# A change to a kernel

A Trainium2 kernel in Tile. Each change is traced through the code before it is run; then its result is given, and at the end why.

## The reference

~~~python
import math
import jax
import jax.numpy as jnp
from jax import lax
import numpy as np
D_MODEL = 1024
BATCH = 1
SEQ = 2048
DEPTH = 1
HEAD_DIM = 64
A_Q_HEADS = 8
A_KV_HEADS = 2
A_WINDOW = 128
B_GROUPS = ((128, 1), (512, 4), (2048, 16))
B_HEADS_PER_GROUP = 8
A_WIDTH = A_Q_HEADS * HEAD_DIM
B_WIDTH = B_HEADS_PER_GROUP * HEAD_DIM
N_BRANCHES = 2
N_BUCKETS = 32
MAX_DISTANCE = 1024
REL_HEADS = A_Q_HEADS + len(B_GROUPS) * B_HEADS_PER_GROUP
PROJ_SIZES = (A_WIDTH, A_KV_HEADS * HEAD_DIM, A_KV_HEADS * HEAD_DIM,
              len(B_GROUPS) * B_WIDTH, len(B_GROUPS) * B_WIDTH, len(B_GROUPS) * B_WIDTH,
              A_WIDTH, B_WIDTH, N_BRANCHES * D_MODEL)
IN_WIDTH = sum(PROJ_SIZES)
EPS = 1e-6
NEG_INF = -1e30
kernel_name = "hybrid_gated_window_dilated_attention_block"
def rms_norm(x, gain):
    xf = x.astype(jnp.float32)
    y = xf * lax.rsqrt(jnp.mean(xf * xf, axis=-1, keepdims=True) + EPS)
    return (y * gain.astype(jnp.float32)).astype(x.dtype)
def t5_bucket(rel):
    half = N_BUCKETS // 2
    max_exact = half // 2
    ret = (rel > 0).astype(jnp.int32) * half
    n = jnp.abs(rel)
    nf = jnp.maximum(n, max_exact).astype(jnp.float32)
    large = max_exact + (jnp.log(nf / max_exact) / math.log(MAX_DISTANCE / max_exact)
                         * (half - max_exact)).astype(jnp.int32)
    large = jnp.minimum(large, half - 1)
    return ret + jnp.where(n < max_exact, n, large)
def banded_attention(q, k, v, half_window, stride, bias_table, sink):
    bsz, L, H, dh = q.shape
    KV = k.shape[2]
    G = H // KV
    blk = half_window
    nb = -(-L // blk)
    Lp = nb * blk
    pad = Lp - L
    qb = jnp.pad(q, ((0, 0), (0, pad), (0, 0), (0, 0))).reshape(bsz, nb, blk, KV, G, dh)
    def windows(t):
        tp = jnp.pad(t, ((0, 0), (blk, blk + pad), (0, 0), (0, 0))).reshape(bsz, nb + 2, blk, KV, dh)
        return jnp.concatenate([tp[:, :-2], tp[:, 1:-1], tp[:, 2:]], axis=2)
    kw = windows(k)
    vw = windows(v)
    scores = jnp.einsum('bnqkgd,bnmkd->bkgnqm', qb, kw).astype(jnp.float32)
    qi = jnp.arange(blk)
    mi = jnp.arange(3 * blk)
    rel = mi[None, :] - blk - qi[:, None]
    bias = bias_table[t5_bucket(rel * stride)]
    bias = bias.transpose(2, 0, 1).reshape(KV, G, 1, blk, 3 * blk).astype(jnp.float32)
    blocks = jnp.arange(nb)[:, None, None] * blk
    qpos = blocks + qi[None, :, None]
    kpos = blocks - blk + mi[None, None, :]
    valid = (kpos >= 0) & (kpos < L) & (jnp.abs(kpos - qpos) <= half_window)
    logits = jnp.where(valid, scores + bias, NEG_INF)
    lse = jax.nn.logsumexp(logits, axis=-1)
    if sink is not None:
        lse = jnp.logaddexp(lse, sink.astype(jnp.float32).reshape(KV, G, 1, 1))
    probs = jnp.exp(logits - lse[..., None])
    out = jnp.einsum('bkgnqm,bnmkd->bnqkgd', probs.astype(v.dtype), vw)
    out = out.reshape(bsz, Lp, H, dh)[:, :L]
    lse = lse.transpose(0, 3, 4, 1, 2).reshape(bsz, Lp, H)[:, :L]
    return out, lse
def dilated_group(q, k, v, window, dilation, bias_table):
    bsz, S, H, dh = q.shape
    L = S // dilation
    def to_sub(t):
        return t.reshape(bsz, L, dilation, H, dh).transpose(0, 2, 1, 3, 4).reshape(bsz * dilation, L, H, dh)
    out, lse = banded_attention(to_sub(q), to_sub(k), to_sub(v), window // (2 * dilation),
                                dilation, bias_table, None)
    out = out.reshape(bsz, dilation, L, H, dh).transpose(0, 2, 1, 3, 4).reshape(bsz, S, H, dh)
    lse = lse.reshape(bsz, dilation, L, H).transpose(0, 2, 1, 3).reshape(bsz, S, H)
    return out, lse
def head_rms_norm(t, gain):
    return rms_norm(t, gain)
def setup_inputs(seed: int = 0) -> dict:
    key = jax.random.key(seed)
    ks = jax.random.split(key, 16)
    f32 = jnp.float32
    x = jax.random.normal(ks[0], (BATCH, SEQ, D_MODEL), f32)
    norm_gain = 1.0 + 0.02 * jax.random.normal(ks[1], (DEPTH, D_MODEL), f32)
    w_in = jax.random.normal(ks[2], (DEPTH, D_MODEL, IN_WIDTH), f32) * D_MODEL ** -0.5
    q_norm_a = 1.0 + 0.02 * jax.random.normal(ks[3], (DEPTH, HEAD_DIM), f32)
    k_norm_a = 1.0 + 0.02 * jax.random.normal(ks[4], (DEPTH, HEAD_DIM), f32)
    q_norm_b = 1.0 + 0.02 * jax.random.normal(ks[5], (DEPTH, HEAD_DIM), f32)
    k_norm_b = 1.0 + 0.02 * jax.random.normal(ks[6], (DEPTH, HEAD_DIM), f32)
    sink_a = 0.5 * jax.random.normal(ks[7], (DEPTH, A_Q_HEADS), f32)
    rel_bias = 0.5 * jax.random.normal(ks[8], (N_BUCKETS, REL_HEADS), f32)
    w_branch_a = jax.random.normal(ks[9], (DEPTH, A_WIDTH, D_MODEL), f32) * A_WIDTH ** -0.5
    w_branch_b = jax.random.normal(ks[10], (DEPTH, B_WIDTH, D_MODEL), f32) * B_WIDTH ** -0.5
    b_merge = 0.1 * jax.random.normal(ks[11], (DEPTH, N_BRANCHES, D_MODEL), f32)
    w_out = jax.random.normal(ks[12], (DEPTH, D_MODEL, D_MODEL), f32) * D_MODEL ** -0.5
    return {"x": x, "norm_gain": norm_gain, "w_in": w_in, "q_norm_a": q_norm_a,
            "k_norm_a": k_norm_a, "q_norm_b": q_norm_b, "k_norm_b": k_norm_b,
            "sink_a": sink_a, "rel_bias": rel_bias, "w_branch_a": w_branch_a,
            "w_branch_b": w_branch_b, "b_merge": b_merge, "w_out": w_out}
def reference(x, norm_gain, w_in, q_norm_a, k_norm_a, q_norm_b, k_norm_b, sink_a,
              rel_bias, w_branch_a, w_branch_b, b_merge, w_out):
    bsz, S, D = x.shape
    n_groups = len(B_GROUPS)
    scale = HEAD_DIM ** -0.5
    split_idx = [int(i) for i in np.cumsum(PROJ_SIZES)[:-1]]
    for layer in range(DEPTH):
        h = rms_norm(x, norm_gain[layer])
        proj = h @ w_in[layer]
        qa, ka, va, qb, kb, vb, ga, gb, mg = jnp.split(proj, split_idx, axis=-1)
        qa = head_rms_norm(qa.reshape(bsz, S, A_Q_HEADS, HEAD_DIM), q_norm_a[layer]) * scale
        ka = head_rms_norm(ka.reshape(bsz, S, A_KV_HEADS, HEAD_DIM), k_norm_a[layer])
        va = va.reshape(bsz, S, A_KV_HEADS, HEAD_DIM)
        ya, _ = banded_attention(qa, ka, va, A_WINDOW, 1, rel_bias[:, :A_Q_HEADS], sink_a[layer])
        ya = ya.reshape(bsz, S, A_WIDTH) * jax.nn.silu(ga)
        qb = head_rms_norm(qb.reshape(bsz, S, n_groups, B_HEADS_PER_GROUP, HEAD_DIM), q_norm_b[layer]) * scale
        kb = head_rms_norm(kb.reshape(bsz, S, n_groups, B_HEADS_PER_GROUP, HEAD_DIM), k_norm_b[layer])
        vb = vb.reshape(bsz, S, n_groups, B_HEADS_PER_GROUP, HEAD_DIM)
        outs = []
        lses = []
        for g, (window, dilation) in enumerate(B_GROUPS):
            c0 = A_Q_HEADS + g * B_HEADS_PER_GROUP
            o, l = dilated_group(qb[:, :, g], kb[:, :, g], vb[:, :, g], window, dilation,
                                 rel_bias[:, c0:c0 + B_HEADS_PER_GROUP])
            outs.append(o)
            lses.append(l)
        alpha = jax.nn.softmax(jnp.stack(lses, axis=0), axis=0)
        yb = jnp.sum(alpha[..., None].astype(x.dtype) * jnp.stack(outs, axis=0), axis=0)
        yb = yb.reshape(bsz, S, B_WIDTH) * jax.nn.silu(gb)
        br_a = ya @ w_branch_a[layer]
        br_b = yb @ w_branch_b[layer]
        gates = jax.nn.sigmoid(mg.reshape(bsz, S, N_BRANCHES, D).astype(jnp.float32)
                               + b_merge[layer].astype(jnp.float32)).astype(x.dtype)
        merged = gates[:, :, 0] * br_a + gates[:, :, 1] * br_b
        x = x + merged @ w_out[layer]
    return x
_drawn_inputs = setup_inputs
def setup_inputs(seed=0):
    import zlib
    import numpy as np
    out = dict(_drawn_inputs(seed))
    spreads = {}
    factors = {'norm_gain': 8.0,
     'q_norm_a': 8.0,
     'k_norm_a': 8.0,
     'q_norm_b': 8.0,
     'k_norm_b': 8.0,
     'sink_a': 8.0,
     'rel_bias': 3.027,
     'b_merge': 8.0}
    for name, (base, spread) in spreads.items():
        noise = np.random.default_rng([zlib.crc32(name.encode()), seed]).standard_normal(out[name].shape)
        drawn = base * np.exp(spread * noise) if base else spread * noise
        out[name] = jnp.asarray(drawn.astype(out[name].dtype))
    for name, factor in factors.items():
        out[name] = (out[name] * factor).astype(out[name].dtype)
    return out
~~~

## The kernel

This version passes the check below. Parts that the changes do not touch are left out, as marked.

~~~python
from contextlib import ExitStack
import heapq
import numpy as np
import concourse.bass as bass
import concourse.tile as tile
from concourse import mybir
from concourse.masks import make_identity
F32 = mybir.dt.float32
F16 = mybir.dt.float16
I32 = mybir.dt.int32
AF = mybir.ActivationFunctionType
OP = mybir.AluOpType
# ... lines 13 to 15 left out
S = 2048
D = 1024
NT = S // 128
NCH = D // 128
# ... lines 20 to 26 left out
SE = S + 256
NG = 12
def unit_order():
    us = [("A", 0, 0)]
    for p in range(4):
# ... lines 32 to 34 left out
        us.append(("B", p, 2))
        us.append(("B", p, 0))
    return us
UNITS = unit_order()
NU = len(UNITS)
NPAIR = 8 * NU
# ... lines 41 to 47 left out
B_MERGE = (-0.037, 0.133, 0.333, 0.507, 0.665, 0.991)
Y_PART = (-0.02, 0.571, 0.797, 0.981, 1.031)
GATE = (-0.062, 0.084, 0.255)
W_STEP = (0.1, 0.6, 1.9, 0.445, 4.186, 0.117, 0.301)
W_MAX = (3.542, 3.596)
# ... lines 53 to 73 stand in the diff
PT_BUFS = 4
N_BIAS_A = 384
N_BIAS_B = 256
def block_kernel(tc, x, w_units, w_gate, w_mrg, w_out, w_bra, w_brk, gain, qkg, sink, bias_a, bias_b, b_merge, out):
    nc = tc.nc
    V = nc.vector
    A = nc.scalar
    G = nc.gpsimd
    T = nc.tensor
    es = ExitStack()
    cst = es.enter_context(tc.tile_pool(name="cst", bufs=1))
    xs = ExitStack()
    xp = xs.enter_context(tc.tile_pool(name="xp", bufs=1, side="right"))
    wps = ExitStack()
    wp = wps.enter_context(tc.tile_pool(name="wp", bufs=2, side="right"))
    sm = es.enter_context(tc.tile_pool(name="sm", bufs=4))
    us = es.enter_context(tc.tile_pool(name="us", bufs=1))
    ubuf = us.tile([128, 192], F32, name="ubuf")
# ... lines 92 to 96 left out
    done = set()
# ... lines 98 to 101 left out
    XH = xp.tile([128, NCH, SE], F16, name="XH")
    XL = xp.tile([128, NCH, SE], F16, name="XL")
    gp2, gi2 = [], []
# ... lines 105 to 116 left out
    wtiles = {}
# ... lines 118 to 120 left out
    def split_tiles(u):
        wfull[u] = [wp.tile([128, 3584], F16, name=f"w{k}") for k in "hl"]
        return [t[:, :3072].rearrange("p (a b) -> p a b", b=384) for t in wfull[u]]
    def w_load(u, parts=(0, 1, 2, 3)):
# ... lines 125 to 131 left out
    def norm_sum(sq, n=4):
        if held[0]:
            return None
        held[0] = held[1]
        ps = norm_bank[0]()
        T.matmul(ps[:, 0:n], lhsT=ones[:], rhs=sq, start=True, stop=True)
        return ps[:, 0:n]
# ... lines 139 to 159 left out
        ps = norm_sum(wtiles[u][3][:])
        if ps is None:
            return False
        wtiles[u][3] = ps
    def w_pow(u):
        raw, wh, wl, ps = wtiles[u]
        s, inv = norm_pow(ps)
        wtiles[u] = [raw, s, inv, wh, wl]
# ... lines 168 to 189 left out
    def rs_guess(a, n):
        y = sm.tile([128, 10], F32, name="rs_y")
        A.activation(y[:, :n], a, AF.Ln)
        A.activation(y[:, :n], y[:, :n], AF.Exp, scale=-0.5)
        return y[:, :n]
    def rs_newton(a, yv, r, n, pool):
        t = sm.tile([128, 10], F32, name="rs_t")
        tv = t[:, :n]
        if pool:
            G.tensor_tensor(tv, yv, yv, OP.mult)
            G.tensor_tensor(tv, tv, a, OP.mult)
            G.tensor_scalar(tv, tv, -0.5, 1.5, OP.mult, OP.add)
            G.tensor_tensor(r, tv, yv, OP.mult)
        else:
            V.tensor_tensor(tv, yv, yv, OP.mult)
            V.scalar_tensor_tensor(tv, tv, -0.5, a, OP.mult, OP.mult)
            V.scalar_tensor_tensor(r, tv, 1.5, yv, OP.add, OP.mult)
# ... lines 207 to 214 left out
    gp = gps.enter_context(tc.tile_pool(name="gp", bufs=1, side="right"))
# ... lines 216 to 222 left out
    def tproj(ps, wh, wl, c0, q, nch=NCH, XHt=XH, XLt=XL, ch0=0):
        for f in tproj_list(ps, wh, wl, c0, q, nch, XHt, XLt, ch0):
            f()
    def tproj_list(ps, wh, wl, c0, q, nch=NCH, XHt=XH, XLt=XL, ch0=0):
        n = 3 * nch
        ts = slice(512 * q, 512 * q + 512)
        out = []
        for ch in range(ch0, ch0 + nch):
            for w, xx in ((wh, XHt), (wh, XLt), (wl, XHt)):
                i = len(out)
                out.append(lambda w=w, xx=xx, ch=ch, i=i: T.matmul(
                    ps[:], lhsT=w[:, ch, c0:c0 + 128], rhs=xx[:, ch, ts], start=(i == 0), stop=(i == n - 1)))
        return out
    gw = {}
    def g_load(c, raw=None):
        if raw is None:
            raw = sp0.tile([128, NCH, 128], F32, name="graw", bufs=2)[:]
        nc.sync.dma_start(out=raw, in_=w_gate[c])
        gw[c] = [raw]
    def g_square(c):
        gh = sp0.tile([128, NCH, 128], F16, name="gh", bufs=2)
        gl = sp0.tile([128, NCH, 128], F16, name="gl", bufs=2)
        sq = sm.tile([128, 1], F32, name="gsq")
# ... lines 246 to 255 stand in the diff
        ih = ucol()
        V.tensor_scalar(ih[:], inv[:], 0.5 / SX, gp2[0][:], OP.mult, OP.mult)
        gw[c] = (gh, gl, ih, raw, s)
    def g_hi(c):
        gh, gl, ih, raw, s = gw[c]
        A.activation(gh[:], raw, AF.Copy, scale=s[:])
    def g_lo(c):
        gh, gl, ih, raw, s = gw[c]
# ... lines 264 to 273 stand in the diff
            th.append(gp.tile([128, 512], F32, name="yo", bufs=3))
            if m is None:
                A.activation(th[0][:], ps[:], AF.Tanh, scale=ih[:])
            else:
                i = 8 * (m % 2) + m // 2
                A.activation(th[0][:], ps[:], AF.Tanh, bias=bmh[:, i:i + 1], scale=ih[:])
        def gate():
            if m is None:
                V.scalar_tensor_tensor(th[0][:], th[0][:], 1.0, ps[:], OP.add, OP.mult)
            else:
                V.tensor_scalar(th[0][:], th[0][:], 1.0, None, OP.add)
        def store():
            d = gtd[c][:] if m is None else mgd[m % 2, m // 2]
            nc.sync.dma_start(out=d[:, 512 * q:512 * q + 512], in_=th[0][:])
            done.add(("gt", c, q))
        return tanh, gate, store
    heap, seq = [], [0]
    def at(t, f, *args):
        seq[0] += 1
        heapq.heappush(heap, (t, seq[0], f, args))
    now = [0.0]
    def until(t):
        while heap and heap[0][0] <= t:
            now[0], _, f, args = heapq.heappop(heap)
            f(*args)
    def chain(steps):
        steps = sorted(steps, key=lambda e: e[0])
        done = [0]
        def go(k):
            if done[0] < k or steps[k][1](*steps[k][2:]) is False:
                at(now[0] + .04, go, k)
            else:
                done[0] = k + 1
        for k, e in enumerate(steps):
            at(e[0], go, k)
    st = ExitStack()
    sp0 = st.enter_context(tc.tile_pool(name="sp0", bufs=1))
# ... lines 311 to 316 left out
    xts, xss, xps = {}, {}, {}
    def x_load(t):
        xts[t] = sp0.tile([128, D], F32, name="xt", bufs=XT_BUFS)
        nc.sync.dma_start(out=xts[t][:], in_=x[128 * t:128 * t + 128, :])
    def small_loads():
        nc.sync.dma_start(out=qg[:], in_=qkg.broadcast_to([128, 4, HD]))
        nc.sync.dma_start(out=snk[:], in_=sink.broadcast_to([128, 8]))
        nc.sync.dma_start(out=bmt[:], in_=b_merge)
# ... lines 325 to 331 stand in the diff
        if t == g[0]:
            xss[g] = [sm.tile([128, 4], F32, name="xss")]
        jk = sp0.tile([128, D], F16, name="jk")
        A.activation(jk[:], xts[t][:], AF.Square, accum_out=xss[g][0][:, t - g[0]:t - g[0] + 1])
# ... lines 336 to 346 stand in the diff
    gb = sp0.tile([128, D], F32, name="gb")
    def gain_load():
        nc.sync.dma_start(out=gb[:], in_=gain.broadcast_to([128, D]))
    def gain_scale():
# ... lines 351 to 357 stand in the diff
        V.tensor_scalar(gi2[0][:], s[:], 2.0 ** -14, None, OP.mult)
    def x_turn(t, h):
        xps[t, h] = ps = s_p.tile([128, 4, 128], F32, name="s")
        for c in range(4):
            cc = 4 * h + c
            T.transpose(ps[:, c, :], xts[t][:, 128 * cc:128 * cc + 128], idf[:])
    def x_hi(t, h):
        A.activation(XH[:, 4 * h:4 * h + 4, 128 * t:128 * t + 128], xps[t, h][:], AF.Copy)
    def x_lo(t, h):
        ts = slice(128 * t, 128 * t + 128)
        V.tensor_tensor(XL[:, 4 * h:4 * h + 4, ts], xps[t, h][:], XH[:, 4 * h:4 * h + 4, ts], OP.subtract)
        done.add(("x", t, h))
    def x_again(t, X):
        G.tensor_copy(X[:, :, S + 128 * t:S + 128 * t + 128], X[:, :, 128 * t:128 * t + 128])
    def head_gain(b):
        g = cst.tile([128, HD], F32, name=f"g{b}")
        V.scalar_tensor_tensor(g[:], qg[:, 2 * b, :], -(HD ** -0.5), qg[:, 2 * b + 1, :], OP.mult, OP.mult)
        m = sm.tile([128, 1], F32, name="gm")
# ... lines 376 to 378 left out
        isig = ucol()
        nsig = ucol()
        V.tensor_scalar(isig[:], i[:], 2.0 ** -8, None, OP.mult)
        V.tensor_scalar(nsig[:], s[:], -(2.0 ** 8), None, OP.mult)
# ... lines 383 to 445 stand in the diff
    wk = main.enter_context(tc.tile_pool(name="wk", bufs=2, reuse_waits="tile"))
    bp = main.enter_context(tc.tile_pool(name="bp", bufs=1, reuse_waits="tile"))
    def xclass(X, g, r):
        return X[:].rearrange("p c (j d) -> p c d j", d=DIL[g])[:, :, r, :]
    class Unit:
        def __init__(self, u):
            self.kind, self.idx, self.g = UNITS[u]
            self.u = u
            assert ("w", u) in done
            self.wh, self.wl = wtiles[u][3:5]
            if self.kind == "A":
                self.nq, self.nk, self.nv = 4, 1, 1
                self.d, self.n = 1, NT
            else:
                self.nq, self.nk, self.nv = 2, 2, 2
                self.d = DIL[self.g]
                self.n = S // self.d // 128
            self.br = 0 if self.kind == "A" else 1
            self.shift = self.kind == "B" and self.n > 1
            self.v, self.kq, self.t, self.done = {}, {}, {}, {}
            if self.kind == "A" or self.g == 0:
                self.nm = us.tile([128, NT, self.nq], F32, name=f"nm{self.kind}", bufs=2)
# ... lines 468 to 477 left out
        def bias_load(self):
            big = self.u % 2 == 0
# ... lines 480 to 491 left out
    class Pair:
        def __init__(self, un, subsets):
            self.un, self.subsets = un, subsets
            self.nh = un.nq + un.nk
            self.ps, self.vt = {}, {}
        def matmuls(self, i):
# ... lines 498 to 500 left out
            for a, b, aligned in ((0, 128, True), (128, 384, False)) if un.shift else ((0, 384, True),):
                h, lo = subset(0, un.g, r, c, aligned), subset(1, un.g, r, c, aligned)
# ... lines 503 to 563 left out
        def hi(self):
            n = 2 * self.nh
            self.q = self.rw[:, :n * HD].rearrange("p (s h e) -> p s h e", s=2, e=HD)
            A.activation(self.sp[:, :, :self.nh, 0, :], self.q, AF.Copy)
        def lo(self):
            sp, nh = self.sp, self.nh
            V.tensor_tensor(sp[:, :, :nh, 1, :], self.q, sp[:, :, :nh, 0, :], OP.subtract)
# ... lines 571 to 656 left out
        def hi(self):
            n = 2 * len(self.segs)
            self.sp = wk.tile([128, 1536], F16, name="p2", bufs=3)[:, :256 * n]
            A.activation(self.sp[:, :128 * n], self.pr, AF.Copy, scale=PSC)
        def lo(self):
            n = 2 * len(self.segs)
            V.scalar_tensor_tensor(self.sp[:, 128 * n:], self.pr, PSC, self.sp[:, :128 * n], OP.mult, OP.subtract)
# ... lines 664 to 710 left out
        def __init__(self, chunk, q, y):
            self.chunk, self.q, self.y = chunk, q, y
# ... lines 713 to 832 left out
        A.activation(v, v, AF.Square, accum_out=psq[:, 2 * k + half:2 * k + half + 1])
# ... lines 834 to 847 left out
        ps = pj_p.tile([128, 512], F32, name="pj")
# ... lines 849 to 854 left out
        steps = [(t + W_STEP[i], w_load, u + 1, (2 * i, 2 * i + 1)) for i in range(2)]
# ... lines 856 to 873 left out
    while t < NPAIR or heap or any(k >= t for k in fill):
        u, j = divmod(t, 8)
        steps = [(f, args) for f, *args in fill.pop(t, [])]
        if u < NU:
# ... lines 878 to 886 left out
            new = [(r, b) for r, c in subs for b in ([c - 1] if c else []) + ([c] if c == un.n - 1 else [])]
            items = [Item(un, r, b, h0) for r, b in new for h0 in ((0, 2) if un.kind == "A" else (0,))]
# ... lines 889 to 897 left out
        pos = t
        for share, f, i, args in streams:
            until(pos)
            if args is None:
                mm, after = f(i), ()
            else:
                mm, after = f(*args)
            for k, m in enumerate(mm):
                until(pos + share * k / len(mm))
                m()
            pos += share
            for k, a in enumerate(after):
                at(pos + GATE[k], a)
        until(t + .999)
        t += 1
    main.close()
    gps.close()
    PROD = (("A11", 0), ("S1", 2), ("A12", 1), ("S2", 0), ("S4", 2), ("S3", 0), ("A22", 0))
    MM, MM1 = 2.59, 1.335
    tl = ExitStack()
    ps_p = tl.enter_context(tc.tile_pool(name="fps", bufs=8, space=PSUM, reuse_waits="tile"))
    held[1] = False
    norm_bank[0] = lambda: ps_p.tile([128, 512], F32, name="fps")
    tp = tl.enter_context(tc.tile_pool(name="tp", bufs=6, reuse_waits="tile"))
# ... lines 922 to 930 stand in the diff
        return tp.tile([128, 512], F32, name="r2", bufs=3)
# ... lines 932 to 938 stand in the diff
    ysg, yig, msc, bnd, i_o = (ucol() for _ in range(5))
    def y_scale():
        m = sm.tile([128, 1], F32, name="ym")
        V.tensor_reduce(m[:], ymx[:, 8:32], AX.X, OP.max)
        V.tensor_tensor(m[:], m[:], m[:], OP.mult)
        return m
    def y_scales(ps):
        s, _ = norm_pow(ps)
# ... lines 947 to 955 left out
    def s_build(q, ch):
        a, b = slice(512 * q, 512 * q + 512), slice(1024 + 512 * q, 1536 + 512 * q)
        h11, l11, h12, l12 = XH[:, ch, a], XL[:, ch, a], XH[:, 4 + ch, a], XL[:, 4 + ch, a]
        h21, l21, h22, l22 = XH[:, ch, b], XL[:, ch, b], XH[:, 4 + ch, b], XL[:, 4 + ch, b]
        r = {}
# ... lines 961 to 983 stand in the diff
        if f[0] == "S":
            return (SH, SL)[lo][q][:, SJ[f], ch, :]
        c, t0 = ch + 4 * (f != "A11"), 512 * q + 1024 * (f == "A22")
        return X[:, c, t0:t0 + 512]
    def w_sums(b11, b12, b21, b22, like, tile):
        t = [like(tile()), b12] + [like(tile()) for _ in range(2)]
        def f1():
            V.tensor_tensor(t[0], b12, b11, OP.subtract)
        def f2():
            V.tensor_tensor(t[1], b22, b12, OP.subtract)
        def f3():
            V.tensor_tensor(t[2], t[1], b11, OP.add)
        def f4():
            V.tensor_tensor(t[3], b21, t[2], OP.subtract)
        return (b11, t[0], b21, t[2], b22, t[1], t[3]), (f1, f2, f3, f4)
    def forms(srcs, hi, lo, scale, i):
        A.activation(hi(i), srcs[i], AF.Copy, scale=scale)
    def w_ready(dc, b, n):
        u = NU + dc
        def square(i):
            raw = wtiles[u][0]
            if i == 0:
                wtiles[u].append(sm.tile([128, 4], F32, name="wsq"))
            A.activation(t2()[:].rearrange("p (c n) -> p c n", c=2), raw[:, 2 * i:2 * i + 2, :256], AF.Square,
                         accum_out=wtiles[u][1][:, i:i + 1])
        def total():
            wtiles[u].append(norm_sum(wtiles[u][1][:]))
        def power():
            raw, _, ps = wtiles[u]
            s, inv = norm_pow(ps)
            wtiles[u] = [raw, s, inv]
            wtiles[u, "im"] = im = ucol()
            V.tensor_scalar(im[:], inv[:], 0.5 / SX, gp2[0][:], OP.mult, OP.mult)
        at(b, w_load, u)
        for i in range(4):
            at(b + 6.8 + 1.3 * i, square, i)
        at(n, total)
        at(n + .6, power)
    def s_prep(dc, b):
        u = NU + dc
# ... lines 1024 to 1030 stand in the diff
                                lambda t: t[:].rearrange("p (c n) -> p c n", c=4), t4)
            wtiles[u, "forms"] = wh, wl
            r.extend((s, srcs, sums, wh, wl))
        def hi(i):
            s, srcs, _, wh, _ = r
            A.activation(wh[:, i], srcs[i], AF.Copy, scale=s[:])
        def lo(i):
            s, srcs, _, wh, wl = r
            V.scalar_tensor_tensor(wl[:, i], srcs[i], s[:], wh[:, i], OP.mult, OP.subtract)
# ... lines 1040 to 1042 left out
        for k, i in enumerate((0, 1, 2, 3, 4, 5, 6)):
            at(b + .3 + WS * k, hi, i)
            at(b + 1.1 + WS * k, lo, i)
    def std_prep(dc, b):
        u = NU + dc
        def part(i, k):
            if (u, "n") not in wtiles:
                wtiles[u, "n"] = 1
                wtiles[u] += split_tiles(u)
            (w_hi, w_lo)[k](u, i)
        for i in range(4):
            at(b + 1.2 * i, part, i, 0)
            at(b + 1.0 + 1.2 * i, part, i, 1)
# ... lines 1056 to 1061 left out
    class Std:
        def __init__(self, dc, k, q):
            self.dc, self.k, self.q, self.n, self.mm_us = dc, k, q, 1, 5.18
        def mm(self, i):
            w = wtiles[NU + self.dc]
            self.ps = bank()
            return tproj_list(self.ps, w[3], w[4], 128 * self.k, self.q)
        def after(self, i):
            t = t2()
            m_gate(t[:], self.ps[:], self.dc, self.k, std_im(self.dc), 512 * self.q, .2)
    class Seven:
        def mm(self, i):
# ... lines 1074 to 1077 left out
        def after(self, i):
# ... lines 1079 to 1096 left out
        def sum(self, j, b):
            r = self.r[j]
            self.add(r, b)
            self.out(j, r, 1.0)
        def scale(self):
            return 1.0
        def add(self, r, b):
            at(now[0] + .2, lambda: V.tensor_tensor(r[:], b[:], r[:], OP.add))
    class GateS(Seven):
        n, mm_us = 7, MM
        def __init__(self, dc, q):
            self.dc, self.q, self.b, self.r = dc, q, {}, {}
# ... lines 1109 to 1125 left out
    class SiluS(GateS):
        def __init__(self, g, q):
            super().__init__(8 + g, q)
            self.c0 = 2 + 2 * g
            self.y = {}
# ... lines 1131 to 1140 left out
        def add(self, r, b):
            at(now[0] + .2, lambda: V.scalar_tensor_tensor(r[:], b[:], self.scale(), r[:], OP.mult, OP.add))
        def silu(self, src, n, t0, d, own):
            im = wtiles[NU + self.dc, "im"]
            c, k = self.c0 + n, 4 * (self.c0 + n) + t0 // 512
            y, th = self.y[n, t0], t2()
# ... lines 1147 to 1165 left out
    pos = [0.0]
    def emit(g, i):
        until(pos[0])
        mm = g.mm(i)
        us = g.mm_us
# ... lines 1171 to 1178 left out
    def late():
        if pending:
            emit(*pending.pop(0))
    def run(g):
        emit(g, 0)
        if g.n == 1:
            late()
            return
        emit(g, 1)
        late()
        emit(g, 2)
        emit(g, 3)
        late()
        emit(g, 4)
        pending.extend(((g, 5), (g, 6)))
    def run_g(g):
        emit(g, 0)
        late()
        if g.n == 1:
            return
        for i in range(1, 6):
            emit(g, i)
        pending.append((g, 6))
    def flush():
        while pending:
            pos[0] += .3
# ... lines 1205 to 1228 stand in the diff
    at(first + GR * Y_AT + 5, lambda: y_scales(ym[1]))
    wbd = dr.tile([2, 2, 128, 7168], F16, name="wbd")
    wod = dr.tile([128, 7, 2, 4, 512], F16, name="wod")
    def piece(j, m, b):
        raw, r = [], []
        k, c = divmod(j, 2)
        sc = sb if j < 4 else so
        def tile():
            return t3p.tile([128, 256], F32, name="pc", bufs=7)
        def load():
            for h in range(2):
                for n in range(2):
                    t = tile()
                    cs = slice(512 * n + 256 * m, 512 * n + 256 * m + 256)
                    src = w_brk[k, h, c, :, cs] if j < 4 else w_out[n, :, 4 * h + j - 4, 256 * m:256 * m + 256]
                    nc.sync.dma_start(out=t[:], in_=src)
                    raw.append(t[:])
# ... lines 1246 to 1254 left out
        def hi(i):
            A.activation(place(0, i), r[0][0][i], AF.Copy, scale=sc[:])
        def lo(i):
            V.scalar_tensor_tensor(place(1, i), r[0][0][i], sc[:], place(0, i), OP.mult, OP.subtract)
# ... lines 1259 to 1262 left out
        for i in range(7):
            at(b + .9 + PS * i, hi, i)
            at(b + 1.9 + PS * i, lo, i)
        for a, e in ((0, 4), (4, 7)):
            for x in range(2):
                at(b + 1.9 + PS * (e - 1) + 1.0 + .1 * x, store, x, a, e)
    for j in range(16):
        piece(j // 2, j % 2, first + 2 * GR * P_AT[j][0] + P_AT[j][1])
    WB = [None, None]
    def wbf(k, x):
        return WB[k][x][:, :7168].rearrange("p (f c m n) -> p f c m n", f=7, c=2, m=4)
    def wb_load(k):
        if WB[k] is None:
            WB[k] = [big(x) for x in "hl"]
# ... lines 1277 to 1297 stand in the diff
    def y_build(s, k, b, b0=None):
        r = {}
        def load():
            r[0] = y = [WB[k][h][:, 7168:].bitcast(F32).rearrange("p (c t) -> p c t", c=4) for h in range(2)]
            for h in range(2):
                t0 = 128 * s + 1024 * h
                nc.sync.dma_start(out=y[h], in_=ytd[4 * k:4 * k + 4, :, t0:t0 + 128].rearrange("c p t -> p c t"))
        def sums(n):
            if n == 0:
                y = r[0]
                a11, a12, a21, a22 = y[0][:, 0:2], y[0][:, 2:4], y[1][:, 0:2], y[1][:, 2:4]
                u, v = (t2()[:].rearrange("p (s c n) -> p s c n", s=2, c=2) for _ in range(2))
                r[1] = (a11, u[:, 0], a12, u[:, 1], v[:, 1], v[:, 0], a22)
                r[2] = ((u[:, 0], a21, a22, OP.add), (u[:, 1], u[:, 0], a11, OP.subtract),
                        (v[:, 1], a12, u[:, 1], OP.subtract), (v[:, 0], a11, a21, OP.subtract))
            o, a, b, op = r[2][n]
            V.tensor_tensor(o, a, b, op)
        def hi(i):
            yf[s, k, i] = f = yp.tile([128, 2, 2, 128], F16, name=f"y{k}")
            A.activation(f[:, 0], r[1][i], AF.Copy, scale=ysg[:])
        def lo(i):
            f = yf[s, k, i]
            V.scalar_tensor_tensor(f[:, 1], r[1][i], ysg[:], f[:, 0], OP.mult, OP.subtract)
        at(b if b0 is None else b0, load)
        for n in range(4):
            at(b + Y_S + .4 * n, sums, n)
        for n, i in enumerate((0, 1, 2, 3, 4, 5, 6)):
            at(b + Y_S + .9 + .7 * n, hi, i)
            at(b + Y_S + 1.7 + .7 * n, lo, i)
    y_build(0, 0, pos[0])
    y_build(0, 1, pos[0] + 8.0, pos[0] + .01)
# ... lines 1329 to 1338 stand in the diff
    xs.close()
    rt = ExitStack()
    rp = rt.enter_context(tc.tile_pool(name="rp", bufs=1, side="right", reuse_waits="tile"))
    WO = rp.tile([128, 7, 2, 4, 512], F16, name="WO")
    def wo_load(i):
        nc.sync.dma_start(out=WO[:, i], in_=wod[:, i])
    def g_tiles(s, k):
        for h in range(2):
            for d in range(2):
                gt[s, k, h, d] = t = rp.tile([128, 4, 128], F32, name="g", bufs=16)
                t0 = 128 * s + 1024 * h
                nc.sync.dma_start(out=t[:], in_=mgd[k, 4 * d:4 * d + 4, :, t0:t0 + 128].rearrange("c p t -> p c t"))
    class Branch(Seven):
        n, mm_us = 7, MM1
        def __init__(self, s, k):
            self.s, self.k, self.b, self.r = s, k, {}, {}
# ... lines 1355 to 1382 left out
    def m_build(s, b):
# ... lines 1384 to 1393 left out
        def hi(i):
            mf[s, i] = f = rp.tile([128, 2, 4, 128], F16, name="mf", bufs=8)
            A.activation(f[:, 0], r[1][i], AF.Copy, scale=msc[:])
        def lo(i):
            f = mf[s, i]
            V.scalar_tensor_tensor(f[:, 1], r[1][i], msc[:], f[:, 0], OP.mult, OP.subtract)
# ... lines 1400 to 1407 left out
        def __init__(self, s):
            self.s, self.b, self.r, self.x = s, {}, {}, {}
# ... lines 1410 to 1498 left out
    w_mrg = np.stack([
        _rows(np.concatenate([w[:, 6400 + 128 * c:6528 + 128 * c], w[:, 7424 + 128 * c:7552 + 128 * c]], axis=1))
        for c in range(8)] + [_rows(w[:, 5632 + 256 * c:5888 + 256 * c]) for c in range(3)])
# ... lines 1502 to 1518 left out
    arrays, args = {}, []
# ... lines 1520 to 1528 left out
~~~

## The check

Each version is built for the chip and then run in the instruction-level simulator with its race detector on. The run must end, and the outputs must be finite and agree with the reference within bounds. A version can fail by a data race, a semaphore race, a deadlock, NaN or inf, wrong values, a read of memory that it has not written, or a refusal by the build. The simulator fills memory that was never written with NaN and refuses most reads of bytes that still belong to an earlier tile. Tile gives a tile its slot at its first write; tiles of one tag take their slots in the order in which the code first writes them, while other ready work may be reordered; a deadlock over slots is found when the kernel is built.

## Change 1, to the kernel above

~~~diff
--- before.py
+++ after.py
@@ -53,21 +53,25 @@
 G_PREP = (5.907,)
 N_PREP = (5.948, 6.756, 7.277)
 Y_MAX = (0.02, 0.445, 0.485)
-S_AT = (0.2, 44.0)
-R8, PS, Y_AT, WS, WF = {3: 4.0}, 1.2, 11.3, 2.0, .3
-P_AT = ((0, 24.0), (1, 8.0), (1, 18.0), (1, 28.0), (2, 20.0), (3, 8.0), (3, 18.0), (3, 28.0), (4, 20.0),
-        (5, 8.0), (5, 18.0), (5, 28.0), (6, 2.0), (6, 12.0), (6, 22.0), (6, 32.0))
+S_AT, S_P, S_G = (0.2, 32.0), (7.6, 9.5), 3.5
+R8, PS, Y_AT, WS, WF = {}, 1.2, 14.3, 2.0, .3
+W_AT, WB_AT = {3: (.5, 14.0), 2: (31.0, 46.0)}, 16.3
+P_AT = ((2, 20.0), (3, 4.0), (3, 13.0), (3, 22.0), (3, 31.0), (4, 20.0), (5, 4.0), (5, 13.0), (5, 22.0), (5, 31.0),
+        (6, 20.0), (7, -2.0), (7, 7.0), (7, 16.0), (7, 25.0), (7, 34.0))
 Y_S = 4.0
 M_AT = {0: (1.0, (5.0, 6.6, 8.2, 9.8, 11.4, 13.0, 14.6)), 1: (1.0, (6.5, 8.7, 10.9, 13.1, 15.3, 17.5, 19.7)),
         7: (.7, (3.5, 5.4, 7.3, 9.2, 11.1, 13.5, 26.4))}
-X_SQ = (5.098, 1.401, 9.651, 2.051)
-X_CH = (9.3, 2.65, 1.024, 0.955, 1.155, 1.305)
-X_ST = (1.3, 0.179)
-X_G = (7.5, 15.282, 45.87)
-X_GP = (2.1, 5.694, 7.094, 7.694, 8.894, 10.194)
-X_GS = 6.5
-X_W = (14.0, 38.0, 48.0, 1.1, 4.8, 5.2, 6.3, 0.6, 50.255)
-X_TH = (0.8, 2.173, 3.5)
+X_LD = ("g", 0, 1, 2, 3, "w0", 4, 5, "w1", 6, 7, 8, 9, 10, 11, 12, 13, "u")
+X_RK = (-35, 21, 20, -9)
+X_TR = 0.6
+X_NR = (-34, -92, 28)
+X_XR = (7, -126, 40, 10)
+X_GR = (29, 49)
+X_TWO = (0, 1, 2, 2)
+X_GF = (6.6, 15.2)
+X_TH = (45, 46, 85, 86, 125, 126, 165, 166)
+X_US = dict(look=0.25, land=4.3, next=1.45, late=.12, sq=1.14, st=.17, ln=.2, nw=.75, sc=1.24, tr=.8, hi=.5, lo=.62, gs=2.1, pw=1.3,
+            gh=1.06, gl=1.26, mm=.217, th=.6, gt=.63, us=.83, uh=.75, ul=.82, ag=1.0, tl=1.3)
 XT_BUFS = 14
 KQ_BUFS = 6
 VT_BUFS = 10
@@ -246,10 +250,7 @@
         A.activation(gh[:], gw[c][0], AF.Square, accum_out=sq[:])
         gw[c] += [gh, gl, sq]
     def g_sum(c):
-        ps = norm_sum(gw[c][3][:], 1)
-        if ps is None:
-            return False
-        gw[c][3] = ps
+        gw[c][3] = norm_sum(gw[c][3][:], 1)
     def g_pow(c):
         raw, gh, gl, ps = gw[c]
         s, inv = norm_pow(ps)
@@ -264,10 +265,16 @@
         V.scalar_tensor_tensor(gl[:], raw, s[:], gh[:], OP.mult, OP.subtract)
         done.add(("g", c))
     def g_step(c, q):
-        assert ("g", c) in done
         gh, gl, ih = gw[c][:3]
         ps = pj_p.tile([128, 512], F32, name="pj")
-        return tproj_list(ps, gh, gl, 0, q), gate_steps(ps, c, q, ih, None)
+        ts = slice(512 * q, 512 * q + 512)
+        out = []
+        for w, xx in ((gh, XH), (gh, XL), (gl, XH)):
+            for ch in range(NCH):
+                i = len(out)
+                out.append(lambda w=w, xx=xx, ch=ch, i=i: T.matmul(
+                    ps[:], lhsT=w[:, ch, :], rhs=xx[:, ch, ts], start=(i == 0), stop=(i == 23)))
+        return out, gate_steps(ps, c, q, ih, None)
     def gate_steps(ps, c, q, ih, m):
         th = []
         def tanh():
@@ -325,7 +332,7 @@
     def small_scales():
         V.tensor_scalar(nsnk[:], snk[:], -1.0, None, OP.mult)
         V.tensor_scalar(bmh[:], bmt[:], 0.5, None, OP.mult)
-    groups = {0: (0, 1), 1: (0, 1), 2: (2, 3), 3: (2, 3)}
+    groups = {t: tuple(i for i in range(4) if X_TWO[i] == X_TWO[t]) for t in range(4)}
     groups.update((t, tuple(range(t - t % 4, t - t % 4 + 4))) for t in range(4, NT))
     def x_square(t):
         g = groups[t]
@@ -336,11 +343,17 @@
     def x_stats(g):
         ss = xss[g][0][:, :len(g)]
         V.tensor_scalar(ss, ss, 1.0 / (D * SX * SX), EPS / (SX * SX), OP.mult, OP.add)
-        xss[g] = [ss, rs_guess(ss, len(g))]
+        xss[g] = [ss]
+    def x_guess(g):
+        if g[0] == 12:
+            A.preload_act_table_set("natural_log_exp_and_others")
+        xss[g].append(rs_guess(xss[g][0], len(g)))
     def x_newton(g):
         ss, y = xss[g]
         xss[g] = sm.tile([128, 4], F32, name="xr")
-        rs_newton(ss, y, xss[g][:, :len(g)], len(g), len(g) > 2)
+        r = xss[g][:, :len(g)]
+        rs_newton(ss, y, r, len(g), False)
+        V.tensor_scalar(r, r, gi2[0][:], None, OP.mult)
     def x_scale(t):
         i = t - groups[t][0]
         V.scalar_tensor_tensor(xts[t][:], xts[t][:], xss[groups[t]][:, i:i + 1], gb[:], OP.mult, OP.mult)
@@ -351,7 +364,6 @@
         m = sm.tile([128, 1], F32, name="gm")
         V.tensor_reduce(m[:], gb[:], AX.X, OP.max, apply_absolute_value=True)
         s, i = pow2(m[:], "x")
-        V.tensor_scalar(gb[:], gb[:], s[:], 2.0 ** -14, OP.mult, OP.mult)
         gp2.append(ucol())
         gi2.append(ucol())
         V.tensor_scalar(gp2[0][:], i[:], 2.0 ** 14, None, OP.mult)
@@ -383,63 +395,104 @@
         GT.append(g)
         ISIG.append(isig)
         NSIG.append(nsig)
-    for t in range(XT_BUFS):
-        at(.01 * t, x_load, t)
-    at(.025, gain_load)
-    at(X_GS, gain_scale)
-    at(.035, g_load, 0)
-    at(.075, g_load, 1)
-    at(2.0, small_loads)
-    def scale_time(t):
-        return X_CH[0] + X_CH[1] * t
-    def ready_time(t):
-        return scale_time(t) + sum(X_CH[2:])
+    A.preload_act_table_set("natural_log_exp_and_others")
+    class Order:
+        def __init__(self):
+            self.steps, self.end, self.free, self.on = {}, {}, {}, {}
+        def add(self, name, eng, us, deps, rank, f, *args, first=0.0):
+            assert name not in self.steps
+            self.on[name] = eng
+            self.steps[name] = (eng, us, deps, rank, f, args, first)
+        def start(self, name):
+            eng, _, deps, _, _, _, first = self.steps[name]
+            if any(d not in self.end for d in deps):
+                return None
+            late = X_TR if name[0] == "tr" and name[1] > 3 else X_US["late"]
+            return max([first, self.free.get(eng, 0.0)] + [self.end[d] + (0 if self.on.get(d) == eng else late) for d in deps])
+        def run(self):
+            while self.steps:
+                best = {}
+                for n, s in self.steps.items():
+                    t = self.start(n)
+                    if t is not None:
+                        best.setdefault(s[0], []).append((t, s[3], n))
+                eng, c = min(best.items(), key=lambda e: min(e[1])[0])
+                t0 = min(c)[0]
+                t, _, n = min((x for x in c if x[0] <= t0 + (0 if eng == "T" else X_US["look"])), key=lambda x: x[1])
+                eng, us, _, _, f, args, _ = self.steps.pop(n)
+                self.end[n] = self.free[eng] = t + us
+                at(t, f, *args)
+    od = Order()
+    us_ = X_US
+    n = 0
+    for k in X_LD:
+        for i in range(4 if k == "u" else 1):
+            f, args = {"g": (gain_load, ()), "u": (w_load, (0, (i,)))}.get(k, (x_load, (k,)))
+            if k in ("w0", "w1"):
+                f, args = g_load, (int(k[1]),)
+            at(.001 * n, f, *args)
+            od.end["ld", k, i] = us_["land"] + us_["next"] * n
+            n += 1
+            if n == 8:
+                at(.001 * n, small_loads)
+    od.add("gs", "V", us_["gs"], [("ld", "g", 0)], 0, gain_scale)
     for t in range(NT):
-        b = X_SQ[0] + X_SQ[1] * t if t < 4 else X_SQ[2] + X_SQ[3] * (t - 4)
-        at(b, x_square, t)
-        if t == groups[t][-1]:
-            at(b + X_ST[0], x_stats, groups[t])
-            at(b + X_ST[0] + X_ST[1], x_newton, groups[t])
-        b = scale_time(t)
-        at(b, x_scale, t)
+        g = groups[t]
+        if t >= XT_BUFS:
+            od.add(("ld", t, 0), "S", 3.0, [("tr", t - XT_BUFS, 1)], 0, x_load, t)
+        od.add(("sq", t), "A", us_["sq"], [("ld", t, 0)], X_RK[t // 4] + 10 * t, x_square, t)
+        if t == g[-1]:
+            od.add(("st", g), "V", us_["st"], [("sq", i) for i in g], 10 * g[0] + X_NR[0], x_stats, g)
+            od.add(("ln", g), "A", us_["ln"], [("st", g)], 10 * g[0] + X_NR[1], x_guess, g)
+            od.add(("nw", g), "V", us_["nw"], [("ln", g), "gs"], 10 * g[0] + X_NR[2], x_newton, g)
+        od.add(("sc", t), "V", us_["sc"], [("nw", g)], 10 * t + X_XR[0], x_scale, t)
         for h in range(2):
-            b = scale_time(t) + X_CH[2] + X_CH[5] * h
-            at(b, x_turn, t, h)
-            at(b + X_CH[3], x_hi, t, h)
-            at(b + X_CH[3] + X_CH[4], x_lo, t, h)
+            k = 2 * t + h
+            od.add(("tr", t, h), "T", us_["tr"] if t < 4 else .5, [("sc", t)] + ([("lo", (k - 3) // 2, (k - 3) % 2)] if k > 2 else []),
+                   10 * t + X_XR[1], x_turn, t, h)
+            od.add(("hi", t, h), "A", us_["hi"], [("tr", t, h)], 10 * t + X_XR[2], x_hi, t, h)
+            od.add(("lo", t, h), "V", us_["lo"], [("hi", t, h)], 10 * t + X_XR[3], x_lo, t, h)
         if t < 2:
             for k in range(2):
-                at(ready_time(t) + 1.0 + 1.2 * k, x_again, t, (XH, XL)[k])
-        if t + XT_BUFS < NT:
-            at(ready_time(t), x_load, t + XT_BUFS)
+                od.add(("ag", t, k), "G", us_["ag"], [("lo", t, 1)], 0, x_again, t, (XH, XL)[k])
     for c in range(2):
-        b = X_G[c]
-        chain([(b + d, f, c) for d, f in zip(X_GP[1:], (g_square, g_sum, g_pow, g_hi, g_lo))])
-    at(X_W[0], w_load, 0)
-    steps = [(X_W[2] + X_W[4], w_sum, 0), (X_W[2] + X_W[5], w_pow, 0)]
+        r = X_GR[c]
+        od.add(("gq", c), "A", us_["sq"], [("ld", f"w{c}", 0)], r, g_square, c, first=X_GF[c])
+        od.add(("gm", c), "T", .15, [("gq", c)] + ([("gp", 0)] if c else []), r, g_sum, c)
+        od.add(("gp", c), "V", us_["pw"], [("gm", c), "gs"], r, g_pow, c)
+        od.add(("gh", c), "A", us_["gh"], [("gp", c)], r, g_hi, c)
+        od.add(("gl", c), "V", us_["gl"], [("gh", c)], r + 9, g_lo, c)
+    gates = [(q, c) for q in range(4) for c in range(2)]
+    steps = {}
+    def gate_mm(i, k):
+        if k == 0:
+            steps[i] = g_step(gates[i][1], gates[i][0])
+        steps[i][0][k]()
+    def gate_after(i, k):
+        steps[i][1][k]()
+    for i, (q, c) in enumerate(gates):
+        for k in range(24):
+            deps = [("mm", i, k - 1) if k else ("mm", i - 1, 23)] if i or k else []
+            if k == 0:
+                deps += [("gh", c)] + ([("gt", i - 2)] if i > 1 else [])
+            if k < 16 and k % 4 == 0:
+                deps += [("hi" if k < 8 else "lo", t, k // 4 % 2) for t in range(4 * q, 4 * q + 4)]
+            if k == 16:
+                deps += [("gl", c)]
+            od.add(("mm", i, k), "T", us_["mm"], deps, 1000 + i, gate_mm, i, k)
+        od.add(("th", i), "A", us_["th"], [("mm", i, 23), ("ln", groups[11 if i < 2 else 15])], X_TH[i], gate_after, i, 0)
+        od.add(("gt", i), "V", us_["gt"], [("th", i)], 100 + i, gate_after, i, 1)
+        od.add(("gx", i), "S", .1, [("gt", i)], 100 + i, gate_after, i, 2)
     for i in range(4):
-        steps += [(X_W[2] + X_W[3] * i, w_square, 0, i),
-                  (X_W[2] + X_W[6] + X_W[3] * i, w_hi, 0, i), (X_W[2] + X_W[6] + X_W[7] + X_W[3] * i, w_lo, 0, i)]
-    chain(steps)
-    at(X_W[8], head_gain, 0)
-    at(X_W[8] + 1.5, head_gain, 1)
-    at(X_W[8] + 3, small_scales)
-    def stream(pos, share, mm):
-        for k, m in enumerate(mm):
-            until(pos + share * k / len(mm))
-            m()
-        return pos + share
-    pos = 0
-    for q in range(4):
-        ready = ready_time(4 * q + 3) + .1
-        pos = max(pos, ready)
-        until(pos)
-        assert all(("x", t, h) in done for t in range(4 * q, 4 * q + 4) for h in range(2))
-        for c in range(2):
-            mm, after = g_step(c, q)
-            pos = stream(pos, 5.2, mm)
-            for k, f in enumerate(after):
-                at(pos + X_TH[k], f)
+        od.add(("uq", i), "A", us_["us"], [("ld", "u", i)], 150 + i, w_square, 0, i, first=38.0)
+        od.add(("uh", i), "A", us_["uh"], ["up"], 150 + i, w_hi, 0, i)
+        od.add(("ul", i), "V", us_["ul"], [("uh", i)], 160 + i, w_lo, 0, i)
+    od.add("um", "T", .15, [("uq", i) for i in range(4)] + [("gp", 1)], 150, w_sum, 0)
+    od.add("up", "V", us_["pw"], ["um", "gs"], 150, w_pow, 0)
+    od.add("h0", "V", 1.6, [("st", groups[7])], 170, head_gain, 0, first=46.0)
+    od.add("h1", "V", 1.6, ["h0"], 170, head_gain, 1)
+    od.add("ss", "V", .2, ["h1"], 171, small_scales)
+    od.run()
     until(1e9)
     st.close()
     A.preload_act_table_set("natural_log_exp_and_others")
@@ -922,9 +975,11 @@
     sp4 = tl.enter_context(tc.tile_pool(name="sp4", bufs=2, reuse_waits="tile"))
     def big(k):
         return sp4.tile([128, 8192], F16, name=f"big{k}")
-    SH, SL = ([big(k)[:].rearrange("p (j c n) -> p j c n", j=4, c=4) for _ in range(2)] for k in "hl")
+    SH, SL = ([big(k)[:].rearrange("p (j c n) -> p j c n", j=4, c=4) for _ in range(2)][::-1] for k in "hl")
+    t4s = ExitStack()
+    t4p = t4s.enter_context(tc.tile_pool(name="t4p", bufs=3, reuse_waits="tile"))
     t3s = ExitStack()
-    t3p = t3s.enter_context(tc.tile_pool(name="t3p", bufs=7, reuse_waits="tile"))
+    t3p = t3s.enter_context(tc.tile_pool(name="t3p", bufs=8, reuse_waits="tile"))
     def t2():
         return tp.tile([128, 512], F32, name="t2")
     def r2():
@@ -932,7 +987,7 @@
     def t3():
         return t3p.tile([128, 512], F32, name="t3")
     def t4():
-        return t3p.tile([128, 512], F32, name="t4", bufs=3)
+        return t4p.tile([128, 512], F32, name="t4")
     def bank():
         return ps_p.tile([128, 512], F32, name="fps")
     (sb, ib), (so, io) = (scales[k] for k in "bo")
@@ -961,23 +1016,22 @@
         def split(j, s):
             A.activation(SH[q][:, j, ch, :], s, AF.Copy)
             V.tensor_tensor(SL[q][:, j, ch, :], s, SH[q][:, j, ch, :], OP.subtract)
-        def new(k, a, b, op):
+        def new(k, a, b, op, E=V):
             r[k] = t3()
-            V.tensor_tensor(r[k][:], a, b, op)
+            E.tensor_tensor(r[k][:], a, b, op)
         def more(k, a, op):
             V.tensor_tensor(r[k][:], r[k][:], a, op)
         def hi(j, k):
             A.activation(SH[q][:, j, ch, :], r[k][:], AF.Copy)
         def lo(j, k):
             V.tensor_tensor(SL[q][:, j, ch, :], r[k][:], SH[q][:, j, ch, :], OP.subtract)
-        return ((0, lambda: new(0, l21, l22, OP.add)), (1, lambda: new(1, h21, h22, OP.add)),
-                (2, lambda: more(1, r[0][:], OP.add)), (2.1, lambda: hi(0, 1)),
-                (3, lambda: new(5, l11, l21, OP.subtract)), (4, lambda: new(3, h11, h21, OP.subtract)),
-                (5, lambda: more(3, r[5][:], OP.add)), (5.1, lambda: hi(2, 3)), (6, lambda: lo(0, 1)),
-                (7, lambda: new(2, r[1][:], h11, OP.subtract)), (8, lambda: more(2, l11, OP.subtract)),
-                (8.1, lambda: hi(1, 2)), (9, lambda: lo(2, 3)),
-                (10, lambda: new(4, h12, r[2][:], OP.subtract)), (11, lambda: more(4, l12, OP.add)),
-                (11.1, lambda: hi(3, 4)), (12, lambda: lo(1, 2)), (13, lambda: lo(3, 4)))
+        pool = ((0, lambda: new(0, l21, l22, OP.add, G)), (1, lambda: new(1, h21, h22, OP.add, G)),
+                (2, lambda: new(5, l11, l21, OP.subtract, G)), (3, lambda: new(3, h11, h21, OP.subtract, G)))
+        rest = (lambda: more(1, r[0][:], OP.add), lambda: hi(0, 1), lambda: more(3, r[5][:], OP.add), lambda: hi(2, 3),
+                lambda: new(2, r[1][:], h11, OP.subtract), lambda: more(2, l11, OP.subtract), lambda: lo(0, 1),
+                lambda: hi(1, 2), lambda: new(4, h12, r[2][:], OP.subtract), lambda: more(4, l12, OP.add),
+                lambda: lo(2, 3), lambda: hi(3, 4), lambda: lo(1, 2), lambda: lo(3, 4))
+        return pool, rest
     SJ = {"S1": 0, "S2": 1, "S3": 2, "S4": 3}
     def xform(f, lo, ch, q):
         X = (XH, XL)[lo]
@@ -1024,7 +1078,7 @@
         r = []
         def split():
             raw, s, inv = wtiles[u]
-            wtiles[u] += split_tiles(u)
+            split_tiles(u)
             wh, wl = (w[:].rearrange("p (f c n) -> p f c n", f=7, c=4) for w in wfull[u])
             v = raw[:, :, :256]
             srcs, sums = w_sums(v[:, 0:4, 0:128], v[:, 0:4, 128:256], v[:, 4:8, 0:128], v[:, 4:8, 128:256],
@@ -1205,24 +1259,28 @@
             late()
     for q in range(2):
         for ch in range(4):
-            for d, f in s_build(q, ch):
-                at(S_AT[q] + 8.8 * ch + .62 * d, f)
-    SEQ = ((8, 0), (8, 1), (3, 0), (3, 1), (9, 0), (9, 1), (4, 0), (4, 1), (10, 0), (10, 1),
-           (5, 0), (5, 1), (6, 0), (6, 1))
+            b, e = S_AT[q] + S_P[q] * ch, S_P[q] / 14
+            pool, rest = s_build(q, ch)
+            for d, f in pool:
+                at(b - S_G + .1 * d, f)
+            for d, f in enumerate(rest):
+                at(b + e * d, f)
+    SEQ = ((3, 0), (2, 0), (3, 1), (2, 1), (8, 0), (8, 1), (4, 0), (4, 1), (9, 0), (9, 1), (5, 0), (5, 1), (10, 0), (10, 1),
+           (6, 0), (6, 1), (7, 0))
     GR = 18.13
-    first = 16 * 5.18
-    w_ready(2, .5, 21.0)
-    std_prep(2, 23.0)
-    ready = 31.0
-    for dc, free in ((8, -2.3), (3, 0), (9, 2), (4, 4), (10, 6), (5, 8), (6, 10)):
+    first = 8 * 5.18
+    for dc, (l, b) in W_AT.items():
+        w_ready(dc, l, b - 2.5)
+        s_prep(dc, b)
+        ready = b + 1.2 + 7 * WS
+    for dc, free in ((8, 3), (4, 4), (9, 6), (5, 8), (10, 10), (6, 12), (7, 14)):
         ready += R8.get(dc, 0)
         b = max(first + GR * free + (WF if free > 0 else .3), ready + 22.0)
         w_ready(dc, ready, b - 2.5)
         s_prep(dc, b)
         ready = b + 1.2 + 7 * WS
-    b = max(ready, first + GR * 11)
-    w_ready(7, b, b + 21)
-    std_prep(7, b + 23.0)
+    at(first + GR * 14 + .3 + 1.3 + WS * 6, lambda: nc.sync.dma_start(out=wtiles[NU + 7][0][:, 0:4, 128:256], in_=w_mrg[7][:, 0:4, 128:256]))
+    std_prep(7, first + GR * 16 + WF)
     ym = []
     at(first + GR * Y_AT, lambda: ym.append(y_scale()))
     at(first + GR * Y_AT + 4, lambda: ym.append(norm_sum(ym[0][:], 1)))
@@ -1277,21 +1335,21 @@
         for a, b in ((0, 4), (4, 7)):
             for x in range(2):
                 nc.sync.dma_start(out=WB[k][x][:, 1024 * a:1024 * b], in_=wbd[k, x, :, 1024 * a:1024 * b])
-    at(first + GR * 13 + 8.5, wb_load, 0)
-    for dc in (1, 2):
-        for q in range(4):
-            for k in range(2):
-                run_g(Std(dc, k, q))
+    at(first + GR * WB_AT, wb_load, 0)
+    for q in range(4):
+        for k in range(2):
+            run_g(Std(1, k, q))
+    for i, (dc, q) in enumerate(SEQ):
+        run_g(GateS(dc, q) if dc < 8 else SiluS(dc - 8, q))
+        if i == 3:
+            until(pos[0])
+            t3s.close()
+            t3s = ExitStack()
+            t3p = t3s.enter_context(tc.tile_pool(name="t3q", bufs=1, reuse_waits="tile"))
+    run_g(Std(7, 0, 1))
     until(pos[0])
     t3s.close()
-    t3s = ExitStack()
-    t3p = t3s.enter_context(tc.tile_pool(name="t3q", bufs=1, reuse_waits="tile"))
-    for dc, q in SEQ:
-        run_g(GateS(dc, q) if dc < 8 else SiluS(dc - 8, q))
-    run_g(Std(7, 0, 0))
-    run_g(Std(7, 1, 0))
-    until(pos[0])
-    t3s.close()
+    t4s.close()
     yp = tl.enter_context(tc.tile_pool(name="yp", bufs=8, reuse_waits="tile"))
     WB[1] = [big(x) for x in "hl"]
     yf, gt, mf = {}, {}, {}
@@ -1329,10 +1387,9 @@
     until(pos[0] + .02)
     wb_load(1)
     p = pos[0]
-    for q in range(1, 4):
-        for k in range(2):
-            run_g(Std(7, k, q))
-    y_build(1, 0, pos[0] + 6.0, p + 20.0)
+    for k, q in ((1, 1), (0, 3), (1, 3)):
+        run_g(Std(7, k, q))
+    y_build(1, 0, pos[0] + 6.0, p + 15.0)
     y_build(1, 1, pos[0] + 14.0, p + 20.1)
     until(pos[0])
     wps.close()
~~~

### Trace

1. The diff, hunk by hunk.
 - Constants: new `X_*` tables, `S_AT`/`S_P`/`S_G`, `R8 = {}`, `Y_AT` 11.3 to 14.3, `W_AT`, `WB_AT`, `P_AT`.
 - `g_sum` loses its retry. `g_step` reorders 24 matmuls into (gh,XH), (gh,XL), (gl,XH) on one `pj` bank.
 - `groups` come from `X_TWO`; `x_stats` is split into `x_guess`; `x_newton` folds in `gi2`, and `gain_scale` stops scaling `gb`.
 - The start phase is re-timed by class `Order`.
 - Tail: `SH`/`SL` lists are reversed, tag `t4` moves to pool `t4p`, `t3p` gets 8 buffers.
 - `s_build` runs four sums on `G`. `s_prep` drops `wtiles[u] +=`.
 - `SEQ`, `first`, the weight timetable, a reload DMA into `wtiles[NU + 7][0]`, and `std_prep(7, ...)`.
 - `wb_load`, the Std/Gate run order, the pool closes, and the last Std runs.

2. `g_sum`: can `norm_sum` return None and break `norm_pow`? `gm` of c=1 depends on `("gp", 0)`, and `um` on `("gp", 1)`; each `gp` calls `norm_pow`. The code that clears `held[0]` is left out, but each sum is emitted after the preceding power, which closes the ordering.

3. `g_step`: is each moving operand written before its matmul? k=0 waits for `hi` of half 0, k=4 for half 1, k=8 and k=12 for `lo` of halves 0 and 1, and k=16 for `gl`. ch runs 0 to 7 within each form, so k=4 is ch=4, the first chunk of half 1. Start is at i=0 and stop at i=23 on one bank. `("gt", i - 2)` precedes the third tile of tag `pj`. Each dependant starts at or after its dependency's end, and each duration is positive, so heap order equals dependency order.

4. Scaling: formerly `gb` took `s * 2**-14`; now `r` takes `gi2[0]`, which is `s * 2**-14`. `nw` depends on "gs", which writes `gi2`. The product in `x_scale` is the same up to rounding.

5. `xss` groups are (0),(1),(2,3), then fours: six tiles over 4 buffers of `sm`. The fifth is first written at `sq` 8, whose load is modelled to land at 4.3+1.45*11=20.25; `nw` of group (0) needs `gs`, about 6.5. The earlier tile's readers are emitted long before. No cycle here.

6. `s_build`: `G.tensor_tensor` has SBUF inputs and an SBUF output, so GpSimd stays off PSUM. Six `t3` tiles per chunk, 8 buffers: chunk 0 takes r0,r1,r5,r3,r2 (5). The next chunk's first three pool ops fall at 4.1, 4.2, 4.3 relative to chunk 0, tiles 6 to 8. Chunk 0's r4 at 8*.543=4.34 is tile 9 and takes r0's slot, whose last reader is the first `rest` entry at 0. Tile 10 takes r5's slot, last read by `more(3, r[5][:], OP.add)` at 1.09. All freeing readers are already emitted, so the slots move on.

7. `SH` read times: `SH[0]` is built by .2+4*7.6=30.6, and (3,0) begins at `first` = 41.44. `SH[1]` is built by 32+38=70, and (3,1) is two gates on, about 75 or later. Which list element was created first does not matter, as the slot goes at first write.

8. Weight timetable, by hand, with WS=2 so `7 * WS` = 14 and first=41.44. After `W_AT`, ready=46+15.2=61.2.
 - dc 8: max(96.13, 83.2)=96.13, ready 111.33.
 - dc 4: max(114.26, 133.33)=133.33, ready 148.53.
 - dc 9: max(150.52, 170.53)=170.53, ready 185.73.
 - dc 5: 207.73, ready 222.93.
 - dc 10: 244.93, ready 260.13.
 - dc 6: 282.13, ready 297.33.
 - dc 7: max(295.56, 319.33)=319.33.
 From dc 4 onward the `ready + 22.0` arm wins, since each unit needs 37.2 while two gates take 36.26.

9. Do forms still precede products? Gate dc 7 starts about 16 gates after `first`, near 329 to 331.5; its `hi(0)` is at 319.63 and `hi(6)` at 331.63, with products 2.59 apart. They do.

10. The reload: why is it there? `w_sums` has `t = [like(tile()), b12] + ...`, and `f2` does `V.tensor_tensor(t[1], b22, b12, OP.subtract)`. `t[1]` is `b12`, which `s_prep` passes as `v[:, 0:4, 128:256]`, a view of `raw`. So `s_prep(7)` destroys those raw columns. `std_prep(7)` later needs the originals, and the DMA rewrites exactly `[:, 0:4, 128:256]`.

11. When is it emitted? At `first + GR * 14 + .3 + 1.3 + WS * 6` = 41.44+253.82+13.6 = 308.86. That assumes b=295.56, where `lo(6)` would be at 308.66, just before it. But b is 319.33. At 308.86 the raw tile has been loaded (297.33) and the four squares emitted (304.13 to 308.03), so the DMA rewrites identical bytes.

12. Could `f2` still come before 308.86? The `at` calls for `split` and the sums are left out. `split` unpacks `raw, s, inv = wtiles[u]` and needs what `power` stores, and `power` is at n+.6 = 319.33-2.5+.6 = 317.43. The list has three entries only from `total`, 316.83. So `f2` follows 316.83 on any reading, and the reload precedes it. Tile orders accesses as the code emits them: reload, then subtraction. No later reload is printed.

13. Then `std_prep(7, first + GR * 16 + WF)` begins at 331.82 and splits `raw` into `w[3]`, `w[4]`. Chunks 0 to 3, columns 128:256, hold b22-b12 in place of b12. `Std.mm` uses columns `128 * self.k`, so k=1 contracts wrong weights over half its channels. `Std(7, 1, 1)` and `Std(7, 1, 3)` are run; they form the second branch's gate for column block 7 over 1024 tokens. The values are finite and the logits are of unrelated weights.

14. `y_scale` at 14.3 gates: (10,1) is entry 13 and its held product 6 is emitted near 14 gates, ending about +2.6, against +5.4. The slack shrinks, but the silu steps are left out; open.

15. `wtiles[u] +=` removal: `std_prep` then appends at indices 3 and 4, so `w[3]`, `w[4]` are the Std forms. Pool closes run t3 before t4, in stack order.

16. Weighing: the misplaced reload is fixed by the printed numbers on every schedule. All its accesses are tracked and written, so no race, NaN or refusal comes from it. The forecast is wrong gate values in part of the output; the remaining risk is a build-time stall not visible in the printed lines.

Verdict before the run: it gives wrong values (chance of passing: 8 in 100).

### Result

The version gave wrong values.

~~~text
output 0 (1, 2048, 1024): relative error 1.666e-01 (under 2e-2 is asked for); farthest at (0, 939, 925): 8.683704376220703 for 61.34052658081055
~~~

## Trying a fix

Steps 11 to 13 found it: the reload runs before `f2`. Token 939 lies in 512 to 1023, which `Std(7, 1, 1)` gates; column 925 proves little, since `w_out` mixes columns. The relative error 1.666e-01 is consistent with wrong gates over part of the tokens.

~~~diff
--- before.py
+++ after.py
@@ -1280,6 +1280,6 @@
         s_prep(dc, b)
         ready = b + 1.2 + 7 * WS
-    at(first + GR * 14 + .3 + 1.3 + WS * 6, lambda: nc.sync.dma_start(out=wtiles[NU + 7][0][:, 0:4, 128:256], in_=w_mrg[7][:, 0:4, 128:256]))
-    std_prep(7, first + GR * 16 + WF)
+    at(b + 1.3 + WS * 6, lambda: nc.sync.dma_start(out=wtiles[NU + 7][0][:, 0:4, 128:256], in_=w_mrg[7][:, 0:4, 128:256]))
+    std_prep(7, max(first + GR * 16 + WF, ready))
     ym = []
     at(first + GR * Y_AT, lambda: ym.append(y_scale()))
~~~

With b=319.33, `lo(6)` falls at 332.43, the reload at 332.63 and `std_prep` at ready=334.53, so the restored columns follow every form that reads `t[1]`. The last `part` falls at 339.13, before the first `Std(7, ...)`, near 347. The reload also precedes `wb_load`, at 336.96, on the sync queue. No tile is added. The small slack of `y_scale` and unprinted steps remain the risk. Chance of passing: 86 in 100.

The patched version passed the check.

The run confirms that the reload's place was the fault of this check; the patched version was not run on a chip. The patch cures it, because the columns are restored after `lo(6)` and before `std_prep` reads them. `std_prep` starts at 334.53 instead of 331.82, and at 331.82 its first `part` would still come before the reload at 332.63. The forecast's "near 347" rests on the left-out lines of `emit`. No run tested any other hunk alone.

## Why change 1 failed

Tile keeps conflicting accesses to a tile in the order in which the code emits them; it does not know that a DMA is meant to undo a later subtraction. A reload must therefore be emitted after the overwrite and after the last form that reads the overwritten values. Before the change unit 7 had no `s_prep`: `w_ready(7, b, b + 21)` loaded `raw` and only `std_prep` split it. A chip would compute the same wrong gates (not run).

The trace in hindsight. The verdict before the run was right. Steps 8 and 10 to 13 decided it, and they hold: the recounted timetable, and the reload set against the earliest possible `f2`.

Step 2 rested on left-out lines (where `held[0]` is cleared). Step 12 did not need the unseen `at` calls of `s_prep`, since its bound through `total` and `power` holds wherever they stand. The first result settles the stall left open in step 16 and the None feared in step 2, since the build and run ended with finite output. The doubt of step 14 about `y_scale` is answered, as far as this check goes, by the patched version, which keeps `Y_AT` = 14.3.

To carry over. When a schedule restores a buffer after an in-place overwrite, compute the overwrite's actual time through every `max` in the timetable and check that the restore is emitted after it and after the last reader of the overwritten values, and before the next reader of the restored ones.
